# MLP RMSNorm row scale moved from the normalised input to the FF1 output, with ReLU and square exchanged between VectorE and ScalarE

A Trainium2 kernel in raw Bass, reviewed for correctness before it was run.

## The reference

~~~python
import jax, jax.numpy as jnp
from jax import lax
import numpy as np
D_MODEL = 1024
BATCH = 1
SEQ = 512
DEPTH = 1
HEAD_DIM = 64
SB_HEADS = 8
SA_HEADS = 8
SA_KV_HEADS = 2
IDX_HEADS = 8
IDX_DIM = 32
TOPK_MAX = 256
Q_BLOCK = 128
D_FF = 4 * D_MODEL
EPS = 1e-6
SB_W = SB_HEADS * HEAD_DIM
SA_QW = SA_HEADS * HEAD_DIM
SA_KVW = SA_KV_HEADS * HEAD_DIM
IDX_QW = IDX_HEADS * IDX_DIM
SPLIT_SIZES = (SB_W, SB_W, SB_W, SA_QW, SA_KVW, SA_KVW, IDX_QW, IDX_DIM, IDX_HEADS, D_MODEL, D_MODEL)
PROJ_W = SB_W * 3 + SA_QW + 2 * SA_KVW + IDX_QW + IDX_DIM + IDX_HEADS + 2 * D_MODEL
kernel_name = "hybrid_stickbreak_dsa_gated_block"
def _rmsnorm(x, g):
    xf = x.astype(jnp.float32)
    xf = xf * lax.rsqrt(jnp.mean(xf * xf, axis=-1, keepdims=True) + EPS)
    return (xf * g.astype(jnp.float32)).astype(x.dtype)
def _split_cols(p):
    offs = np.cumsum(SPLIT_SIZES)[:-1].tolist()
    return jnp.split(p, offs, axis=-1)
def _stick_breaking(q, k, v):
    B, S, H, D = q.shape
    nblk = S // Q_BLOCK
    scale = D ** -0.5
    key_pos = jnp.arange(S)
    def block(i):
        qb = lax.dynamic_slice_in_dim(q, i * Q_BLOCK, Q_BLOCK, axis=1)
        z = jnp.einsum('bthd,bshd->bhts', qb, k,
                       preferred_element_type=jnp.float32) * scale
        qpos = i * Q_BLOCK + jnp.arange(Q_BLOCK)
        causal = key_pos[None, :] < qpos[:, None]
        log_beta = jax.nn.log_sigmoid(z)
        log_1mb = jnp.where(causal, jax.nn.log_sigmoid(-z), 0.0)
        later = lax.cumsum(log_1mb, axis=3, reverse=True) - log_1mb
        attn = jnp.where(causal, jnp.exp(log_beta + later), 0.0)
        return jnp.einsum('bhts,bshd->bthd', attn.astype(v.dtype), v)
    out = lax.map(block, jnp.arange(nblk))
    return out.transpose(1, 0, 2, 3, 4).reshape(B, S, H * D)
def _gather_rows(a, idx):
    return jax.vmap(lambda ab, ib: ab[ib])(a, idx)
def _dsa_attention(q, k, v, q_idx, k_idx, w_idx, slopes, top_k):
    B, S, Hq, D = q.shape
    Hkv = k.shape[2]
    G = Hq // Hkv
    Hi, Di = q_idx.shape[2], q_idx.shape[3]
    nblk = S // Q_BLOCK
    key_pos = jnp.arange(S)
    slopes_g = slopes.reshape(Hkv, G)
    def block(i):
        start = i * Q_BLOCK
        qpos = start + jnp.arange(Q_BLOCK)
        qb = lax.dynamic_slice_in_dim(q, start, Q_BLOCK, axis=1)
        qib = lax.dynamic_slice_in_dim(q_idx, start, Q_BLOCK, axis=1)
        wb = lax.dynamic_slice_in_dim(w_idx, start, Q_BLOCK, axis=1)
        rel = jnp.einsum('bthd,bsd->bths', qib, k_idx,
                         preferred_element_type=jnp.float32) * (Di ** -0.5)
        score = jnp.einsum('bth,bths->bts', wb.astype(jnp.float32), jax.nn.relu(rel))
        score = jnp.where(key_pos[None, None, :] <= qpos[None, :, None], score, -jnp.inf)
        _, idx = lax.top_k(score, top_k)
        valid = idx <= qpos[None, :, None]
        k_sel = _gather_rows(k, idx)
        v_sel = _gather_rows(v, idx)
        qg = qb.reshape(B, Q_BLOCK, Hkv, G, D)
        s = jnp.einsum('btgrd,btkgd->btgrk', qg, k_sel,
                       preferred_element_type=jnp.float32) * (D ** -0.5)
        dist = (qpos[None, :, None] - idx).astype(jnp.float32)
        s = s - slopes_g[None, None, :, :, None] * dist[:, :, None, None, :]
        s = jnp.where(valid[:, :, None, None, :], s, -jnp.inf)
        p = jax.nn.softmax(s, axis=-1)
        o = jnp.einsum('btgrk,btkgd->btgrd', p.astype(v.dtype), v_sel)
        return o.reshape(B, Q_BLOCK, Hq * D)
    out = lax.map(block, jnp.arange(nblk))
    return out.transpose(1, 0, 2, 3).reshape(B, S, Hq * D)
def setup_inputs(seed: int = 0) -> dict:
    key = jax.random.key(seed)
    ks = jax.random.split(key, 16)
    L = DEPTH
    def nrm(k, shape, fan_in):
        return jax.random.normal(k, shape, jnp.float32) * (fan_in ** -0.5)
    def gain(k, shape):
        return 1.0 + 0.02 * jax.random.normal(k, shape, jnp.float32)
    return {
        "x": jax.random.normal(ks[0], (BATCH, SEQ, D_MODEL), jnp.float32),
        "norm_mix": gain(ks[1], (L, D_MODEL)),
        "w_in": nrm(ks[2], (L, D_MODEL, PROJ_W), D_MODEL),
        "q_norm_sb": gain(ks[3], (L, HEAD_DIM)),
        "k_norm_sb": gain(ks[4], (L, HEAD_DIM)),
        "q_norm_sa": gain(ks[5], (L, HEAD_DIM)),
        "k_norm_sa": gain(ks[6], (L, HEAD_DIM)),
        "w_branch_sb": nrm(ks[7], (L, SB_W, D_MODEL), SB_W),
        "w_branch_sa": nrm(ks[8], (L, SA_QW, D_MODEL), SA_QW),
        "w_out": nrm(ks[9], (L, D_MODEL, D_MODEL), D_MODEL),
        "norm_mlp": gain(ks[10], (L, D_MODEL)),
        "w_ff1": nrm(ks[11], (L, D_MODEL, D_FF), D_MODEL),
        "w_ff2": nrm(ks[12], (L, D_FF, D_MODEL), D_FF),
    }
def reference(x, norm_mix, w_in, q_norm_sb, k_norm_sb, q_norm_sa, k_norm_sa,
              w_branch_sb, w_branch_sa, w_out, norm_mlp, w_ff1, w_ff2):
    B, S, _ = x.shape
    top_k = min(TOPK_MAX, S // 4)
    slopes = jnp.exp2(-8.0 * jnp.arange(1, SA_HEADS + 1, dtype=jnp.float32) / SA_HEADS)
    for l in range(DEPTH):
        h = _rmsnorm(x, norm_mix[l])
        proj = h @ w_in[l]
        (q_sb, k_sb, v_sb, q_sa, k_sa, v_sa,
         q_ix, k_ix, w_ix, g_sb, g_sa) = _split_cols(proj)
        q_sb = _rmsnorm(q_sb.reshape(B, S, SB_HEADS, HEAD_DIM), q_norm_sb[l])
        k_sb = _rmsnorm(k_sb.reshape(B, S, SB_HEADS, HEAD_DIM), k_norm_sb[l])
        v_sb = v_sb.reshape(B, S, SB_HEADS, HEAD_DIM)
        o_sb = _stick_breaking(q_sb, k_sb, v_sb)
        q_sa = _rmsnorm(q_sa.reshape(B, S, SA_HEADS, HEAD_DIM), q_norm_sa[l])
        k_sa = _rmsnorm(k_sa.reshape(B, S, SA_KV_HEADS, HEAD_DIM), k_norm_sa[l])
        v_sa = v_sa.reshape(B, S, SA_KV_HEADS, HEAD_DIM)
        q_ix = q_ix.reshape(B, S, IDX_HEADS, IDX_DIM)
        w_ix = w_ix * (IDX_HEADS ** -0.5)
        o_sa = _dsa_attention(q_sa, k_sa, v_sa, q_ix, k_ix, w_ix, slopes, top_k)
        merged = (jax.nn.sigmoid(g_sb) * (o_sb @ w_branch_sb[l])
                  + jax.nn.sigmoid(g_sa) * (o_sa @ w_branch_sa[l]))
        x = x + merged @ w_out[l]
        h2 = _rmsnorm(x, norm_mlp[l])
        x = x + jnp.square(jax.nn.relu(h2 @ w_ff1[l])) @ w_ff2[l]
    return x
_drawn_inputs = setup_inputs
def setup_inputs(seed=0):
    import zlib
    import numpy as np
    out = dict(_drawn_inputs(seed))
    spreads = {}
    factors = {'q_norm_sb': 8.0, 'k_norm_sb': 8.0, 'q_norm_sa': 8.0, 'k_norm_sa': 8.0, 'norm_mlp': 3.367}
    for name, (base, spread) in spreads.items():
        noise = np.random.default_rng([zlib.crc32(name.encode()), seed]).standard_normal(out[name].shape)
        drawn = base * np.exp(spread * noise) if base else spread * noise
        out[name] = __import__('jax').numpy.asarray(drawn.astype(out[name].dtype))
    for name, factor in factors.items():
        out[name] = (out[name] * factor).astype(out[name].dtype)
    return out
~~~

## The kernel before

This version passed the check below.

Parts that the change does not touch are left out, as marked.

~~~python
from contextlib import ExitStack
import concourse.bass as bass
from concourse import mybir
ALU = mybir.AluOpType
ACT = mybir.ActivationFunctionType
AX = mybir.AxisListType
F32 = mybir.dt.float32
F32R = mybir.dt.float32r
I32 = mybir.dt.int32
BF16 = mybir.dt.bfloat16
P = 128
S = 512
D = 1024
FF = 4 * D
TB = S // P
KD = D // P
HD = 64
SBH = 8
SAH, SAKV = 8, 2
GQ = SAH // SAKV
IXH, IXD = 8, 32
TOPK = min(256, S // 4)
EPS = 1e-6
MASKED = -1e30
TAKEN = -3e38
C_QSB, C_KSB, C_VSB, C_QSA, C_KVI = 0, 512, 1024, 1536, 2048
C_KW = 2560
C_GATE = 2600
RAW, CUT, SLAB = 4, 2, 2048
GROUPS = [C_KVI, C_QSB, C_KSB, C_QSA, C_VSB]
KVI, QSB, KSB, QSA, VSB = range(5)
SL_PROJ = 0
SL_GATE = SL_PROJ + 2 * len(GROUPS)
SL_BR = SL_GATE + 8
SL_OUT = SL_BR + 4
SL_FF = SL_OUT + 4
FG = 8
A11, S2, A12, S1, S4, S3, A22 = range(7)
HI = [A11, A12, S1, S2, S3, S4, A22]
LAST_BANK = [0, 1, 4, 5, 6, 7, 2, 3]
ZCOL = [0, 512, 1024, 896]
ZW = 1280
WARM = (2, 7)
def block_kernel(nc, x, norm_mix, w_in, q_norm_sb, k_norm_sb, q_norm_sa, k_norm_sa,
                 w_branch_sb, w_branch_sa, w_out, norm_mlp, w_ff1, w_ff2, out):
    ctx = ExitStack()
    with ctx:
        def sb(name, shape, dt, where=ctx):
            return where.enter_context(nc.sbuf_tensor(name, shape, dt))
        def sem(name):
            return ctx.enter_context(nc.semaphore(name))
# ... lines 52 to 116 left out
        SQ = 8
# ... lines 118 to 120 left out
        h11, h21, h12, h22 = (t[:, :, a:a + 256] for t in (hid_e, hid_o) for a in (0, 256))
        sums = qo_sb[:, 4:8, :].rearrange("p q (j t) -> p q j t", j=2)
        sum_of = {S1: sums[:, 0], S2: sums[:, 1], S3: sums[:, 2], S4: sums[:, 3]}
        left = {A11: h11, A12: h12, A22: h22, **sum_of}
        left_hi, left_lo = (t[:, 0:7, :].rearrange("p q (j t) -> p q j t", j=2) for t in (a_hi, a_lo))
        raw_f, raw_w = [raw[:, (SL_FF + j) % RAW, :] for j in (0, 1)], [raw[:, (SL_FF + j) % RAW, :] for j in (2, 3)]
        b11, b12, b21, b22 = (r.rearrange("p (j n c) -> p n j c", j=2, n=2)[:, n] for r in raw_w for n in (0, 1))
        def pair(t):
            return t.rearrange("p (j c) -> p j c", j=2)
        t1, t2 = (pair(qT_sa[:, 2 * j:2 * j + 2, :].rearrange("p a b -> p (a b)")) for j in (0, 1))
        t3, t4 = pair(slot(10, 2)), t2
        right = {A11: b11, S2: t2, A12: b21, S1: t1, S4: b22, S3: t3, A22: t4}
        zsum = [slot(8), slot(9)]
        home3 = [(pair(cut3_hi[:, a:a + 1024]), pair(cut3_lo[:, a:a + 1024])) for a in (0, 1024)] + [
            (pair(home_hi[:, :]), pair(home_lo[:, :]))]
        home4 = [(pair(cut_hi[:, s, a:a + 1024]), pair(cut_lo[:, s, a:a + 1024])) for s in range(2) for a in (0, 1024)]
        home = [home3[j] for j in (1, 2, 0, 1, 2, 0, 2)]
        last_right = [b11, b21, b12, b22]
        home_last = [home4[0], home4[1], home3[1], home3[0]]
        tok = [slot(0), slot(1)]
        kw_sb = slot(6)
        lg_flat = lg[:, :, :].rearrange("p a b -> p (a b)")
        q_parts = [t[:, 0:2 * S].rearrange("p (a b) -> p a b", a=2) for t in (sp_hi, sp_lo)]
        k_parts = [slot(3).bitcast(F32R), slot(4).bitcast(F32R)]
        q_in, k_in = gates[:, 8:16, :], slot(5)
# ... lines 146 to 152 left out
        MOFF = [0, 128, 384, 768]
# ... lines 154 to 159 left out
        ps = ctx.enter_context(nc.psum_tensor("ps", [P, 8 * S], F32))
# ... lines 161 to 180 left out
        ident_done = sem("ident_done")
        const_made = sem("const_made")
        const_cut = sem("const_cut")
        dist_done = sem("dist_done")
        mask0 = sem("mask0")
        gain_t = sem("gain_t")
        gain_ready = sem("gain_ready")
        kw_hi_done = sem("kw_hi_done")
        kw_cut = sem("kw_cut")
        row_sq = sem("row_sq")
        row_ready = sem("row_ready")
        row_scaled = sem("row_scaled")
        nt_done = sem("nt_done")
        nt_hi = sem("nt_hi")
        nt_cut = sem("nt_cut")
        proj_done = sem("proj_done")
        sq_done = sem("sq_done")
        ss_done = sem("ss_done")
        hr_done = sem("hr_done")
        proj_out = sem("proj_out")
        tr_done = sem("tr_done")
        tr_out = sem("tr_out")
        kix_done = sem("kix_done")
        kix_out = sem("kix_out")
        qix_hi = sem("qix_hi")
# ... lines 206 to 324 left out
        def stationary_weights(i, k, nk, col, dst, rhs_hi, rhs_lo, start, stop):
# ... lines 326 to 329 left out
            return nc.tensor.matmul(dst, w_lo, rhs_hi, start=False, stop=stop)
        def moving_weights(i, k, dst, l_hi, l_lo, start, stop):
            w_hi, w_lo = cut_slot(i, cut_hi, k, 4), cut_slot(i, cut_lo, k, 4)
            nc.tensor.matmul(dst, l_hi, w_hi, start=start, stop=False)
# ... lines 334 to 340 left out
        def _(sp):
# ... lines 342 to 378 left out
            for m in range(TB):
                sp.wait_ge(mg_cut, 4 * (m // 2) + 4)
                if m == 2:
                    sp.dma_start(mlp_gain, norm_mlp.to_broadcast([P, D])).then_inc(mlp_gain_in, 16)
                sp.dma_start(xres[:, m, :], x_d[m * P:(m + 1) * P, :]).then_inc(x2_in[m], 16)
            def load_f(n, half):
                j = (SL_FF + half) % RAW
# ... lines 386 to 402 left out
            load_f(1, 1)
            def load_round(g, f0=True, rest=True):
                if f0:
                    sp.wait_ge(f_lo, 2 * g + 3)
# ... lines 407 to 426 left out
        def _(pool):
# ... lines 428 to 475 left out
            for n in range(32):
# ... lines 477 to 485 left out
                else:
                    pool.wait_ge(bias_done, n)
                    pool.tensor_scalar(bias, sa_bias[(n - 1) % 4][:, 0:w], 2.0 ** (sa_head(n - 1) - sa_head(n)), None,
                                       ALU.mult).then_inc(bias_done, 1)
            for f in range(8):
                pool.wait_ge(br_out, 8 * (f // 4) + 4 + f % 4 + 1)
# ... lines 492 to 494 left out
            def left_low(g, q):
                pool.wait_ge(l_hi, 7 * g + HI.index(q) + 1)
                return pool.tensor_tensor(left_lo[:, q], left[q], left_hi[:, q].bitcast(F32), ALU.subtract).then_inc(l_lo, 1)
            def left_parts(g, first=False):
                if not first:
                    pool.wait_ge(l_lo, 7 * g)
                    pool.wait_ge(s_made, 4 * g)
                pool.wait_ge(f1_sq, 4 * g + 4)
                pool.tensor_tensor(sum_of[S1], h21, h22, ALU.add).then_inc(s_made, 1)
                left_low(g, A11)
                pool.wait_ge(s_made, 4 * g + 1)
                pool.tensor_tensor(sum_of[S2], sum_of[S1], h11, ALU.subtract).then_inc(s_made, 1)
                left_low(g, S2)
                pool.tensor_tensor(sum_of[S3], h11, h21, ALU.subtract).then_inc(s_made, 1)
                pool.wait_ge(s_made, 4 * g + 2)
                pool.tensor_tensor(sum_of[S4], h12, sum_of[S2], ALU.subtract).then_inc(s_made, 1)
                for q in (A12, S1, S4, S3, A22):
                    left_low(g, q)
# ... lines 513 to 515 left out
            for c in range(4):
                pool.wait_ge(hid_hi, c + 1)
                pool.tensor_tensor(left_lo[:, c], pair(hid[:, c, :]), left_hi[:, c].bitcast(F32), ALU.subtract).then_inc(hid_lo, 1)
        @block.scalar
        def _(act):
            A = nc.scalar.activation
            def norm_square(m, src, junk):
                A(junk, src, ACT.Square, accum_out=row_ss[:, m:m + 1]).then_inc(row_sq, 1)
            def norm_hi(u, dst):
                m, hf = divmod(u % 8, 2)
                act.wait_ge(nt_done, u + 1)
                A(dst[:, 4 * hf:4 * hf + 4, m * P:(m + 1) * P],
                  bank(4 + u % 2).rearrange("p (a b) -> p a b", a=4), ACT.Copy).then_inc(nt_hi, 1)
            def act_half(i):
                act.wait_ge(half_in[i], 16)
                A(cut_slot(i, cut_hi, 0, 2), raw[:, i, 0:SLAB // 2], ACT.Copy).then_inc(half_hi, 1)
            nc.scalar.preload_act_table_set("natural_log_exp_and_others")
            for m in range(TB):
# ... lines 534 to 552 left out
            act.wait_ge(gain_t, 1)
            A(gain[:, :], bank(7, 0, 4), ACT.Copy).then_inc(gain_ready, 1)
            act.wait_ge(gain_ready, 1)
            for j in (0, 2):
                A(gain[:, j:j + 1], gain[:, j:j + 1], ACT.Copy, scale=HD ** -0.5).then_inc(gain_ready, 1)
            act.wait_ge(kw_in, 16)
            A(kw_hi, kw_raw, ACT.Copy).then_inc(kw_hi_done, 1)
            def square(n):
                g, m = divmod(n, TB)
                act.wait_ge(proj_done, n + 1)
                if n >= 1:
                    act.wait_ge(ss_done, n)
                w = P if g == KVI else S
                A(slot(2)[:, 0:w], bank(m, 0, w), ACT.Square).then_inc(sq_done, 1)
            def turned(n):
                g, m = divmod(n, TB)
                act.wait_ge(tr_done, n + 1)
                b, t = 4 + n % 2, slice(m * P, (m + 1) * P)
                if g == KVI:
                    A(k_sa[:, t], bank(b, 0, P), ACT.Copy, scale=gain[:, 3:4])
                    A(q_parts[0][:, :, t], bank(b, P, 3 * P).rearrange("p (a b) -> p a b", a=2),
                      ACT.Copy).then_inc(qix_hi, 1)
                else:
                    dst, gj = {QSB: (q_sb, 0), KSB: (kT_sb, 1), QSA: (qT_sa, 2)}[g]
                    A(dst[:, :, t], bank(b).rearrange("p (a b) -> p a b", a=4), ACT.Copy,
                      scale=gain[:, gj:gj + 1]).then_inc(tr_out, 1)
            def index_start():
                act.wait_ge(wT_done, 1)
                A(w_tok[:, :, :], bank(7, 0, TB * IXH).rearrange("p (a b) -> p a b", a=TB), ACT.Copy,
                  scale=IXH ** -0.5).then_inc(w_ready, 1)
                act.wait_ge(ix_stacked, 20 * 16)
                A(q_stack[:, 0:4, :], q_in[:, 0:4, :], ACT.Copy).then_inc(ix_ready, 1)
            def index_relus(part):
                for u in range(4 * part, 4 * part + 4):
                    w = (u // 8 + 2) * P
                    act.wait_ge(rel_done, u + 1)
                    if u >= 2:
                        act.wait_ge(score_done, u - 1)
                    A(rel[u % 2][:, 0:w], bank(6 + u % 2, 0, w), ACT.Relu, scale=IXD ** -0.5).then_inc(relu_done, 1)
            for g in range(5):
                if g == KVI:
# ... lines 594 to 616 left out
            def decay(h):
# ... lines 618 to 622 left out
                act.wait_ge(act_self, 2 * h + 1)
                A(buf, buf, ACT.Exp, scale=-1.0).then_inc(act_self, 1)
            def log_of_decay(h):
                buf = lg[:, h % 2, :]
                act.wait_ge(act_self, 2 * h + 2)
                A(buf, buf, ACT.Ln, bias=1.0).then_inc(ln_done, 1)
            def gate_out(f):
                act.wait_ge(gate_done, f + 1)
                A(gates[:, f, :], bank(7), ACT.Exp, scale=-1.0).then_inc(gate_exp, 1)
            glns = [0]
            def gate_sigmoid(f):
# ... lines 634 to 636 left out
                act.wait_ge(gate_ln, glns[0])
                A(gates[:, f, :], gates[:, f, :], ACT.Exp, scale=-1.0).then_inc(gsb_ready if f < 8 else gsa_ready, 1)
            for c in range(SBH // 2):
                if c:
# ... lines 641 to 652 left out
            for n in range(32 + 2):
# ... lines 654 to 658 left out
                if n >= 2:
# ... lines 660 to 666 left out
                    A(pT[u % 2][:, q % 2, 0:b + 1, q % 4 // 2, :],
                      bank(2 + q % 2, 0, (b + 1) * P).rearrange("p (a b) -> p a b", b=P), ACT.Copy).then_inc(pt_out, 1)
                    if q % 4 == 3 and q < 31:
                        gate_out(8 + q // 4)
# ... lines 671 to 679 left out
            for c in range(8):
                if c == 4:
                    act.wait_ge(osa_out, 8)
                A(b_hi[:, c, :], (oT_sb if c < 4 else qT_sa)[:, c % 4, :], ACT.Copy).then_inc(o_hi, 1)
            gate_out(15)
            gate_sigmoid(15)
            act_cut(SL_BR + 1)
            for q in range(4):
                if q < 4:
                    act_cut(SL_BR + 2 + q)
                if q % 2:
                    for j in range(4):
                        f = 4 * (q // 2) + j
                        act.wait_ge(mg_sum, f + 1)
                        A(a_hi[:, f, :], gates[:, f, :], ACT.Copy).then_inc(mg_hi, 1)
            act_cut(SL_OUT + 2)
            act_cut(SL_OUT + 3)
            def f_high(n, half):
                act.wait_ge(*ff_arrived(half, n))
                A(ff_slab(n, half)[0], raw_f[half], ACT.Copy).then_inc(f_hi, 1)
            f_high(0, 0)
            for m in range(TB + 1):
                if m < TB:
                    act.wait_ge(wo_out, 4 + m + 1)
                    act.wait_ge(row_sq, TB + m)
                    norm_square(TB + m, xres[:, m, :], slot(14, 2))
                if m >= 1:
                    norm_hi(8 + 2 * (m - 1), b_hi)
                    norm_hi(9 + 2 * (m - 1), b_hi)
            def relu(n, c, first=False):
                act.wait_ge(f1_done, 4 * n + c + 1)
                if not first:
                    act.wait_ge(s_made, 4 * (n - 1) + (3 if c % 2 == 0 else 4))
                    act.wait_ge(l_lo, 7 * (n - 1) + (1 if c % 2 == 0 else 7))
                A(hid[:, c, :], bank(6 + c % 2), ACT.Relu).then_inc(f1_relu, 1)
            def left_high(n, q, first=False):
                if q in (A11, A12, A22):
                    act.wait_ge(f1_sq, 4 * n + 4)
                else:
                    act.wait_ge(s_made, 4 * n + q_made[q])
                if not first:
                    act.wait_ge(prod_done, prod_end(n - 1, q))
                A(left_hi[:, q], left[q], ACT.Copy).then_inc(l_hi, 1)
            q_made = {S1: 1, S2: 2, S3: 3, S4: 4}
            t_turn = {S1: 1, S3: 2, S2: 3, A22: 4}
            home_of = {A11: (-1, S1), S2: (-1, A22), A12: (-1, S3), S1: (0, A11), S4: (0, S2), S3: (0, A12), A22: (0, S4)}
            def right_high(g, q, first=False):
# ... lines 727 to 730 left out
                if first and q in (A11, A12):
                    act.wait_ge(f1_done, 2)
                elif not (first and q == S2):
                    back, user = home_of[q]
                    act.wait_ge(prod_done, prod_end(g + back, user))
                A(home[q][0], right[q], ACT.Copy).then_inc(r_hi, 1)
            def hidden_high(c):
                act.wait_ge(f1_sq, 4 * (FG - 1) + c + 1)
                act.wait_ge(prod_done, prod_end(FG - 2, c))
                A(left_hi[:, c], pair(hid[:, c, :]), ACT.Copy).then_inc(hid_hi, 1)
            def last_high(u):
                act.wait_ge(*ff_arrived(2 + u % 2, FG - 1))
                if u < 2:
                    act.wait_ge(f1_done, 4 * (FG - 1) + 2)
                else:
                    act.wait_ge(prod_done, prod_end(FG - 2, (S1, S3)[u - 2]))
                A(home_last[u][0], last_right[u], ACT.Copy).then_inc(last_hi, 1)
            act.wait_ge(wo_done, 8)
            f_high(0, 1)
            relu(0, 0, first=True)
            relu(0, 1, first=True)
            f_high(1, 0)
            relu(0, 2, first=True)
            right_high(0, A11, first=True)
            relu(0, 3, first=True)
            left_high(0, A11, first=True)
            def act_round(g, first=False, final=False):
                right_high(g, S2, first)
                for q in (A12, S1, S2):
                    left_high(g, q, first)
                right_high(g, A12, first)
                act.wait_ge(f1_done, 4 * g + 4)
                f_high(g + 1, 1)
                relu(g + 1, 0)
                for q in (S3, S4, A22):
                    left_high(g, q, first)
                right_high(g, S1)
                right_high(g, S4)
                if final:
                    hidden_high(0)
                relu(g + 1, 1)
            def act_round_end(g):
                act.wait_ge(f1_done, 4 * (g + 1) + 2)
                f_high(g + 2, 0)
                right_high(g, S3)
                relu(g + 1, 2)
                right_high(g, A22)
                right_high(g + 1, A11)
                relu(g + 1, 3)
                left_high(g + 1, A11)
            def act_last_end(g):
                last_high(0)
                hidden_high(1)
                right_high(g, S3)
                relu(g + 1, 2)
                last_high(1)
                last_high(2)
                hidden_high(2)
                right_high(g, A22)
                last_high(3)
                relu(g + 1, 3)
                hidden_high(3)
            act_round(0, first=True)
            act_round_end(0)
            with act.Fori(1, FG - 2) as g:
                act_round(g)
                act_round_end(g)
            act_round(FG - 2, final=True)
            act_last_end(FG - 2)
        @block.vector
        def _(dve):
            count = [0]
            def link(ins):
# ... lines 804 to 806 left out
            V = nc.vector
# ... lines 808 to 812 left out
            V.tensor_copy(mask_b, mask_f).then_inc(const_cut, 1)
            def norm_scale(m, dst, src, g):
                dve.wait_ge(row_ready, m + 1)
                V.scalar_tensor_tensor(out=dst, in0=src, scalar=row_r[:, m:m + 1], in1=g,
                                       op0=ALU.mult, op1=ALU.mult).then_inc(row_scaled, 1)
            def norm_lo(u, hi, lo):
                m, hf = divmod(u % 8, 2)
# ... lines 820 to 845 left out
            def topk_steps():
                for b in range(1, TB):
                    dve.wait_ge(causal_done, b)
                    for r in range(TOPK // 8):
# ... lines 850 to 852 left out
                        yield
                    V.tensor_scalar(topmask[b], topmask[b], TAKEN * 0.5, MASKED, ALU.is_gt, ALU.mult).then_inc(mask_ready, 1)
                    yield
            steps = topk_steps()
# ... lines 857 to 867 left out
            def head_scaled(n):
# ... lines 869 to 877 left out
                if g == QSA:
                    V.tensor_tensor(tok[n % 2].rearrange("p (r g d) -> p g r d", g=2, d=HD),
                                    bank(m).rearrange("p (g r d) -> p g r d", g=2, d=HD),
                                    r.rearrange("p (g r) -> p g r", g=2).unsqueeze(3).to_broadcast([P, 2, 4, HD]),
                                    ALU.mult).then_inc(proj_out, 1)
                else:
                    V.tensor_tensor(tok[n % 2][:, 0:nh * HD].rearrange("p (h d) -> p h d", d=HD),
                                    bank(m, 0, nh * HD).rearrange("p (h d) -> p h d", d=HD),
                                    r.unsqueeze(2).to_broadcast([P, nh, HD]), ALU.mult).then_inc(proj_out, 1)
            def index_scores(part):
                for u in range(4 * part, 4 * part + 4):
# ... lines 889 to 891 left out
                    if h == 0:
                        V.tensor_scalar(topmask[b], src, wgt, None, ALU.mult).then_inc(score_done, 1)
                    else:
                        dve.wait_ge(score_done, u)
                        V.scalar_tensor_tensor(out=topmask[b], in0=src, scalar=wgt, in1=topmask[b],
                                               op0=ALU.mult, op1=ALU.add).then_inc(score_done, 1)
            for g in range(5):
                if g == KVI:
# ... lines 900 to 994 left out
            for n in range(2, 32 + 2):
# ... lines 996 to 1002 left out
                link(V.reciprocal(rcp_l[:, j:j + 1], sum_p[:, j:j + 1]))
                V.tensor_scalar(sa_s[j][:, 0:w], sa_s[j][:, 0:w], rcp_l[:, j:j + 1], None, ALU.mult).then_inc(pn_done, 1)
                topk(0 if n < 8 else 1 if n < 20 else 60)
                if n % 8 in (5, 6) and n < 32:
# ... lines 1007 to 1015 left out
            for q in range(4):
                dve_cut(SL_BR + 2 + q)
                dve.wait_ge(*((gsb_ready, 8) if q % 2 == 0 else (gsa_ready, 4 * (q // 2) + 4)))
                for j in range(4):
                    f = 8 * (q % 2) + 4 * (q // 2) + j
                    dve.wait_ge(br_done, 4 * q + j + 1)
                    V.tensor_tensor(gates[:, f, :], bank(4 * (q % 2) + j), gates[:, f, :], ALU.mult).then_inc(br_out, 1)
                if q % 2:
                    for j in range(4):
# ... lines 1025 to 1032 left out
            for m in range(TB):
                dve.wait_ge(x2_in[m], 16)
                dve.wait_ge(wo_done, m + 1)
                add_to_x(0, m).then_inc(wo_out, 1)
            dve_cut(SL_OUT + 3)
            def f_low(n, half):
                dve.wait_ge(f_hi, 2 * n + half + 1)
                hi, lo = ff_slab(n, half)
                V.tensor_tensor(lo, raw_f[half], hi.bitcast(F32), ALU.subtract).then_inc(f_lo, 1)
            f_low(0, 0)
            for m in range(TB + 1):
                if m < TB:
                    dve.wait_ge(wo_done, 4 + m + 1)
                    add_to_x(1, m).then_inc(wo_out, 1)
                    if m == 0:
                        dve.wait_ge(mlp_gain_in, 16)
                    norm_scale(TB + m, xn2[m % 2], xres[:, m, :], mlp_gain)
                if m >= 1:
                    norm_lo(2 * (TB + m) - 2, b_hi, b_lo)
                    norm_lo(2 * (TB + m) - 1, b_hi, b_lo)
            def square(n, c):
                dve.wait_ge(f1_relu, 4 * n + c + 1)
                V.scalar_tensor_tensor(out=hid[:, c, :], in0=bank(6 + c % 2), scalar=0.0, in1=hid[:, c, :],
                                       op0=ALU.max, op1=ALU.mult).then_inc(f1_sq, 1)
            def right_low(g, q):
                dve.wait_ge(r_hi, 7 * g + q + 1)
                hi, lo = home[q]
                V.tensor_tensor(lo, right[q], hi.bitcast(F32), ALU.subtract).then_inc(r_lo, 1)
            def t1_t3(g, first=False):
                if not first:
                    dve.wait_ge(r_lo, 7 * (g - 1) + 6)
                    dve.wait_ge(t_made, 4 * (g - 1) + 4)
                dve.wait_ge(*ff_arrived(2, g))
                V.tensor_tensor(t1, b12, b11, ALU.subtract).then_inc(t_made, 1)
                dve.wait_ge(*ff_arrived(3, g))
                V.tensor_tensor(t3, b22, b12, ALU.subtract).then_inc(t_made, 1)
# ... lines 1069 to 1077 left out
            BANK = {A11: 0, A12: 0, S2: 2, S3: 2, A22: 2, S1: 4, S4: 4}
            PART = {A12: (0, 0), S1: (2, 1), S4: (0, 1), S3: (2, 1), A22: (2, 0)}
            WROTE = {A11: (-1, S2), S2: (0, A11), A12: (-1, A12), S1: (-1, S3), S4: (-1, S4), S3: (0, S1), A22: (-1, A22)}
# ... lines 1081 to 1093 left out
                            add = V.tensor_tensor(zsum[t], src, zsum[t], ALU.add)
                    else:
                        m, n = PART[q]
                        part = xres[:, m + t, n * 512:(n + 1) * 512]
                        add = V.tensor_tensor(part, src, part, ALU.add)
                    add.then_inc(drained, 1)
            def add_z(m, n, drains):
                for t in range(2):
                    dve.wait_ge(drained, drains + t + 1)
                    part = xres[:, m + t, n * 512:(n + 1) * 512]
                    V.tensor_tensor(part, part, zsum[t], ALU.add).then_inc(z_added, 1)
            f_low(0, 1)
            square(0, 0)
            square(0, 1)
            t1_t3(0, first=True)
            t2_made(0, first=True)
            f_low(1, 0)
            square(0, 2)
            right_low(0, A11)
            square(0, 3)
            def dve_round(g, first=False):
                right_low(g, S2)
                right_low(g, A12)
                square(g + 1, 0)
                drain(g, A11, first)
                drain(g, S2, first)
                right_low(g, S1)
                t4_made(g)
                f_low(g + 1, 1)
                right_low(g, S4)
                square(g + 1, 1)
                drain(g, A12, first)
                right_low(g, S3)
                drain(g, S1, first)
            def dve_round_end(g, first=False):
                f_low(g + 2, 0)
                t1_t3(g + 1)
                square(g + 1, 2)
                drain(g, S4, first)
                right_low(g, A22)
                drain(g, S3, first)
                t2_made(g + 1)
                right_low(g + 1, A11)
                square(g + 1, 3)
                drain(g, A22, first)
            def last_low(u):
                dve.wait_ge(last_hi, u + 1)
                hi, lo = home_last[u]
                V.tensor_tensor(lo, last_right[u], hi.bitcast(F32), ALU.subtract).then_inc(last_lo, 1)
            def dve_last_end(g):
                last_low(0)
                square(g + 1, 2)
                last_low(1)
                drain(g, S4)
                last_low(2)
                right_low(g, A22)
                drain(g, S3)
                add_z(0, 1, 14 * g + 2 * S4)
                last_low(3)
                add_z(2, 1, 14 * g + 2 * S3)
                add_z(2, 0, 14 * g + 2 * S3)
                square(g + 1, 3)
                drain(g, A22, last=True)
                for u in range(8):
                    n, m = divmod(u, TB)
                    part = xres[:, m, n * 512:(n + 1) * 512]
                    dve.wait_ge(last_done, u + 1)
                    dve.wait_ge(drained, 14 * g + 14)
                    dve.wait_ge(z_added, 6)
                    V.tensor_tensor(part, bank(LAST_BANK[u]), part, ALU.add).then_inc(x_final, 1)
            dve.wait_ge(wo_out, 8)
            dve_round(0, first=True)
            dve_round_end(0, first=True)
            with dve.Fori(1, FG - 2) as g:
# ... lines 1168 to 1172 left out
        def _(pe):
            T = nc.tensor
            def norm_turn(m, src):
                pe.wait_ge(row_scaled, m + 1)
                for hf in range(2):
                    u = 2 * m + hf
                    if u >= 2:
                        pe.wait_ge(nt_cut, u - 1)
                    for k in range(4):
                        t = T.transpose(bank(4 + u % 2, k * P, (k + 1) * P),
                                        src[:, (4 * hf + k) * P:(4 * hf + k + 1) * P], ident[:, :])
                    t.then_inc(nt_done, 1)
            def keep_warm(n):
                for _ in range(n):
# ... lines 1187 to 1195 left out
            def slab_ready(i):
                pe.wait_ge(lo_done, i + 1)
            def project_part(g, half, m, between=None, first=False):
                for k in range(4):
                    kk, t = 4 * half + k, slice(m * P, (m + 1) * P)
# ... lines 1201 to 1238 left out
            project_part(KVI, 0, 0, first=True)
            project_part(KVI, 1, 0, first=True).then_inc(proj_done, 1)
            for m in range(1, TB):
                pe.wait_ge(nt_cut, 2 * m + 2)
# ... lines 1243 to 1248 left out
                if m == 2:
                    pe.wait_ge(gains_in, 64)
                    T.transpose(bank(7, 0, 4), gain_rows[:, :], ident[0:4, 0:4]).then_inc(gain_t, 1)
            pe.wait_ge(kw_cut, 1)
            for k in range(KD):
# ... lines 1254 to 1262 left out
            def index_logits(u):
# ... lines 1264 to 1266 left out
                T.matmul(bank(6 + u % 2, 0, (b + 1) * P), q_stack[:, h, b * P:(b + 1) * P],
                         k_stack[:, 0:(b + 1) * P], start=True, stop=True).then_inc(rel_done, 1)
            for g in range(1, 5):
                if g == KSB:
                    index_weights()
                project(g, 0, g == KSB)
                project(g, 1, g == KSB)
            def zt(h, i, t0=None):
                t0 = i if t0 is None else t0
                a = 3 * (h % 2) * S + ZCOL[i]
# ... lines 1277 to 1324 left out
            def sa_scores(pair):
# ... lines 1326 to 1328 left out
                for g in range(SAKV):
                    p = slice(64 * g, 64 * g + 64)
                    T.matmul(bank(g, 0, (b + 1) * P), qT_sa[p, r, b * P:(b + 1) * P],
                             k_sa[p, 0:(b + 1) * P], start=True, stop=True).then_inc(s_done, 1)
            pe.wait_ge(const_cut, 1)
            pe.wait_ge(tr_out, 16)
# ... lines 1335 to 1416 left out
            for m in range(2):
                pe.wait_ge(wo_out, m + 1)
                out_part(1, 0, m)
            slab_ready(SL_OUT + 3)
            for m in range(TB):
                if m >= 2:
                    pe.wait_ge(wo_out, m + 1)
                    out_part(1, 0, m)
                out_part(1, 1, m).then_inc(wo_done, 1)
                if m >= 1:
                    norm_turn(TB + m - 1, xn2[(m - 1) % 2])
            def ff1_part(n, c, a, b):
                w_hi, w_lo = ff_slab(n, c // 2)
                dst = bank(6 + c % 2, a, b)
                for k in range(KD):
                    w = slice(256 * k + (c % 2) * P, 256 * k + (c % 2) * P + P)
                    T.matmul(dst, w_hi[:, w], b_hi[:, k, a:b], start=(k == 0), stop=False)
                    T.matmul(dst, w_hi[:, w], b_lo[:, k, a:b], start=False, stop=False)
                    mm = T.matmul(dst, w_lo[:, w], b_hi[:, k, a:b], start=False, stop=(k == KD - 1))
                return mm
            def ff1(n, c, a=0):
                if c % 2 == 0:
                    pe.wait_ge(f_lo, 2 * n + c // 2 + 1)
                pe.wait_ge(f1_sq, 4 * n + c - 1)
                ff1_part(n, c, a, S).then_inc(f1_done, 1)
            BANK = {A11: 0, A12: 0, S2: 2, S3: 2, A22: 2, S1: 4, S4: 4}
            BEFORE = {A11: (-1, A12), S2: (-1, A22), S1: (-1, S4), A12: (0, A11), S4: (0, S1), S3: (0, S2), A22: (0, S3)}
            def product(g, q, first=False):
                hi, lo = home[q]
                pe.wait_ge(r_lo, 7 * g + q + 1)
                pe.wait_ge(l_lo, 7 * g + q + 1)
                opens = q in (A11, S2, S1, S3)
                back, before = BEFORE[q]
                for t in range(2):
                    if not (first and back):
                        pe.wait_ge(drained, 14 * (g + back) + 2 * before + t + 1)
                    for j in range(2):
                        l_h, l_l = (part[:, q, j, t * P:(t + 1) * P] for part in (left_hi, left_lo))
                        dst = bank(BANK[q] + t)
                        T.matmul(dst, l_h, hi[:, j, :], start=opens and j == 0, stop=False, skip_group_check=True)
                        T.matmul(dst, l_h, lo[:, j, :], start=False, stop=False, skip_group_check=True)
                        mm = T.matmul(dst, l_l, hi[:, j, :], start=False, stop=(j == 1), skip_group_check=True)
                    mm.then_inc(prod_done, 1)
            pe.wait_ge(f_lo, 1)
            pe.wait_ge(nt_cut, 12)
            ff1_part(0, 0, 0, 256)
            norm_turn(TB + 3, xn2[1])
            ff1_part(0, 1, 0, 256)
            pe.wait_ge(nt_cut, 16)
            ff1_part(0, 0, 256, S).then_inc(f1_done, 1)
            ff1_part(0, 1, 256, S).then_inc(f1_done, 1)
            ff1(0, 2)
            ff1(0, 3)
            pe.wait_ge(wo_out, 8)
            def pe_round(g, first=False):
                ff1(g + 1, 0)
                product(g, A11, first)
                product(g, S2, first)
                ff1(g + 1, 1)
                product(g, A12, first)
                product(g, S1, first)
                ff1(g + 1, 2)
                product(g, S4, first)
                product(g, S3, first)
                ff1(g + 1, 3)
                product(g, A22, first)
            pe_round(0, first=True)
            with pe.Fori(1, FG - 1) as g:
                pe_round(g)
            held = 14 * (FG - 2)
            for u in range(8):
                n, m = divmod(u, TB)
                dst = bank(LAST_BANK[u])
                if u in (4, 5):
                    pe.wait_ge(f1_sq, 4 * (FG - 1) + u - 1)
                else:
                    pe.wait_ge(drained, held + 2 * {0: A12, 2: A22, 4: S4}[LAST_BANK[u] // 2 * 2] + u % 2 + 1)
                for c in range(4):
                    if u == 0:
                        pe.wait_ge(hid_lo, c + 1)
                    if c < 2:
                        pe.wait_ge(last_lo, 2 * n + c + 1)
                    l_h, l_l = (part[:, c, m // 2, m % 2 * P:m % 2 * P + P] for part in (left_hi, left_lo))
                    hi, lo = (w[:, c // 2, :] for w in home_last[2 * n + c % 2])
                    T.matmul(dst, l_h, hi, start=(c == 0), stop=False)
                    T.matmul(dst, l_h, lo, start=False, stop=False)
                    mm = T.matmul(dst, l_l, hi, start=False, stop=(c == 3))
                mm.then_inc(last_done, 1)
_INS = ["x", "norm_mix", "w_in", "q_norm_sb", "k_norm_sb", "q_norm_sa", "k_norm_sa",
        "w_branch_sb", "w_branch_sa", "w_out", "norm_mlp", "w_ff1", "w_ff2"]
_OUTS = [((1, S, D), "float32")]
def kernel(**inputs):
# ... lines 1509 to 1514 left out
    for name in _INS:
        a = _np.ascontiguousarray(inputs[name])
        arrays[f"in_{name}_dram"] = a
        args.append(nc.dram_tensor(f"in_{name}_dram", a.shape, _mybir.dt.from_np(a.dtype), kind="ExternalInput").ap())
    for i, (shape, dtype) in enumerate(_OUTS):
        dt = _mybir.dt.from_np(_np.dtype(dtype))
        args.append(nc.dram_tensor(f"out_{i}_dram", shape, dt, kind="ExternalOutput").ap())
# ... lines 1522 to 1526 left out
~~~

## The change

The MLP input is now only multiplied by the gain before it is transposed and cut, so transposes no longer wait for the row statistics. The per-token factor is spread over all partitions by one matmul of a constant matrix with `diag(row_r)`, and VectorE applies it together with the ReLU as it empties each FF1 bank. ScalarE then squares the hidden tile in place. FF1 can reuse its PSUM bank once the VectorE ReLU is done, without waiting for the square.

~~~diff
--- before.py
+++ after.py
@@ -129,8 +129,9 @@
             return t.rearrange("p (j c) -> p j c", j=2)
         t1, t2 = (pair(qT_sa[:, 2 * j:2 * j + 2, :].rearrange("p a b -> p (a b)")) for j in (0, 1))
         t3, t4 = pair(slot(10, 2)), t2
         right = {A11: b11, S2: t2, A12: b21, S1: t1, S4: b22, S3: t3, A22: t4}
+        token_diag, token_r = qT_sa[:, 0, :], dist
         zsum = [slot(8), slot(9)]
         home3 = [(pair(cut3_hi[:, a:a + 1024]), pair(cut3_lo[:, a:a + 1024])) for a in (0, 1024)] + [
             (pair(home_hi[:, :]), pair(home_lo[:, :]))]
         home4 = [(pair(cut_hi[:, s, a:a + 1024]), pair(cut_lo[:, s, a:a + 1024])) for s in range(2) for a in (0, 1024)]
@@ -189,8 +190,11 @@
         kw_cut = sem("kw_cut")
         row_sq = sem("row_sq")
         row_ready = sem("row_ready")
         row_scaled = sem("row_scaled")
+        diag_made = sem("diag_made")
+        token_r_done = sem("token_r_done")
+        token_r_out = sem("token_r_out")
         nt_done = sem("nt_done")
         nt_hi = sem("nt_hi")
         nt_cut = sem("nt_cut")
         proj_done = sem("proj_done")
@@ -705,14 +709,11 @@
                     norm_square(TB + m, xres[:, m, :], slot(14, 2))
                 if m >= 1:
                     norm_hi(8 + 2 * (m - 1), b_hi)
                     norm_hi(9 + 2 * (m - 1), b_hi)
-            def relu(n, c, first=False):
-                act.wait_ge(f1_done, 4 * n + c + 1)
-                if not first:
-                    act.wait_ge(s_made, 4 * (n - 1) + (3 if c % 2 == 0 else 4))
-                    act.wait_ge(l_lo, 7 * (n - 1) + (1 if c % 2 == 0 else 7))
-                A(hid[:, c, :], bank(6 + c % 2), ACT.Relu).then_inc(f1_relu, 1)
+            def hidden_square(n, c):
+                act.wait_ge(f1_relu, 4 * n + c + 1)
+                A(hid[:, c, :], hid[:, c, :], ACT.Square).then_inc(f1_sq, 1)
             def left_high(n, q, first=False):
                 if q in (A11, A12, A22):
                     act.wait_ge(f1_sq, 4 * n + 4)
                 else:
@@ -746,50 +747,52 @@
                     act.wait_ge(prod_done, prod_end(FG - 2, (S1, S3)[u - 2]))
                 A(home_last[u][0], last_right[u], ACT.Copy).then_inc(last_hi, 1)
             act.wait_ge(wo_done, 8)
             f_high(0, 1)
-            relu(0, 0, first=True)
-            relu(0, 1, first=True)
+            act.wait_ge(token_r_done, 1)
+            A(token_r[:, :], bank(4), ACT.Copy, scale=-1.0).then_inc(token_r_out, 1)
+            hidden_square(0, 0)
+            hidden_square(0, 1)
             f_high(1, 0)
-            relu(0, 2, first=True)
+            hidden_square(0, 2)
             right_high(0, A11, first=True)
-            relu(0, 3, first=True)
+            hidden_square(0, 3)
             left_high(0, A11, first=True)
             def act_round(g, first=False, final=False):
                 right_high(g, S2, first)
                 for q in (A12, S1, S2):
                     left_high(g, q, first)
                 right_high(g, A12, first)
                 act.wait_ge(f1_done, 4 * g + 4)
                 f_high(g + 1, 1)
-                relu(g + 1, 0)
+                hidden_square(g + 1, 0)
                 for q in (S3, S4, A22):
                     left_high(g, q, first)
                 right_high(g, S1)
                 right_high(g, S4)
                 if final:
                     hidden_high(0)
-                relu(g + 1, 1)
+                hidden_square(g + 1, 1)
             def act_round_end(g):
                 act.wait_ge(f1_done, 4 * (g + 1) + 2)
                 f_high(g + 2, 0)
                 right_high(g, S3)
-                relu(g + 1, 2)
+                hidden_square(g + 1, 2)
                 right_high(g, A22)
                 right_high(g + 1, A11)
-                relu(g + 1, 3)
+                hidden_square(g + 1, 3)
                 left_high(g + 1, A11)
             def act_last_end(g):
                 last_high(0)
                 hidden_high(1)
                 right_high(g, S3)
-                relu(g + 1, 2)
+                hidden_square(g + 1, 2)
                 last_high(1)
                 last_high(2)
                 hidden_high(2)
                 right_high(g, A22)
                 last_high(3)
-                relu(g + 1, 3)
+                hidden_square(g + 1, 3)
                 hidden_high(3)
             act_round(0, first=True)
             act_round_end(0)
             with act.Fori(1, FG - 2) as g:
@@ -1045,16 +1048,25 @@
                     dve.wait_ge(wo_done, 4 + m + 1)
                     add_to_x(1, m).then_inc(wo_out, 1)
                     if m == 0:
                         dve.wait_ge(mlp_gain_in, 16)
-                    norm_scale(TB + m, xn2[m % 2], xres[:, m, :], mlp_gain)
+                    if m >= 2:
+                        dve.wait_ge(nt_done, 2 * (TB + m) - 2)
+                    dve.wait_ge(wo_out, TB + m + 1)
+                    V.tensor_tensor(xn2[m % 2], xres[:, m, :], mlp_gain, ALU.mult).then_inc(row_scaled, 1)
                 if m >= 1:
                     norm_lo(2 * (TB + m) - 2, b_hi, b_lo)
                     norm_lo(2 * (TB + m) - 1, b_hi, b_lo)
-            def square(n, c):
-                dve.wait_ge(f1_relu, 4 * n + c + 1)
-                V.scalar_tensor_tensor(out=hid[:, c, :], in0=bank(6 + c % 2), scalar=0.0, in1=hid[:, c, :],
-                                       op0=ALU.max, op1=ALU.mult).then_inc(f1_sq, 1)
+                    dve.wait_ge(row_ready, TB + m)
+                    V.tensor_scalar(token_diag[:, (m - 1) * P:m * P], ident[:, :], row_r[:, TB + m - 1:TB + m], None,
+                                    ALU.mult).then_inc(diag_made, 1)
+            def relu(n, c, first=False):
+                dve.wait_ge(f1_done, 4 * n + c + 1)
+                if not first:
+                    dve.wait_ge(s_made, 4 * (n - 1) + (3 if c % 2 == 0 else 4))
+                    dve.wait_ge(l_lo, 7 * (n - 1) + (1 if c % 2 == 0 else 7))
+                V.scalar_tensor_tensor(out=hid[:, c, :], in0=bank(6 + c % 2), scalar=0.0, in1=token_r[:, :],
+                                       op0=ALU.max, op1=ALU.mult).then_inc(f1_relu, 1)
             def right_low(g, q):
                 dve.wait_ge(r_hi, 7 * g + q + 1)
                 hi, lo = home[q]
                 V.tensor_tensor(lo, right[q], hi.bitcast(F32), ALU.subtract).then_inc(r_lo, 1)
@@ -1102,48 +1114,49 @@
                     dve.wait_ge(drained, drains + t + 1)
                     part = xres[:, m + t, n * 512:(n + 1) * 512]
                     V.tensor_tensor(part, part, zsum[t], ALU.add).then_inc(z_added, 1)
             f_low(0, 1)
-            square(0, 0)
-            square(0, 1)
+            dve.wait_ge(token_r_out, 1)
+            relu(0, 0, first=True)
+            relu(0, 1, first=True)
             t1_t3(0, first=True)
             t2_made(0, first=True)
             f_low(1, 0)
-            square(0, 2)
+            relu(0, 2, first=True)
             right_low(0, A11)
-            square(0, 3)
+            relu(0, 3, first=True)
             def dve_round(g, first=False):
                 right_low(g, S2)
                 right_low(g, A12)
-                square(g + 1, 0)
+                relu(g + 1, 0)
                 drain(g, A11, first)
                 drain(g, S2, first)
                 right_low(g, S1)
                 t4_made(g)
                 f_low(g + 1, 1)
                 right_low(g, S4)
-                square(g + 1, 1)
+                relu(g + 1, 1)
                 drain(g, A12, first)
                 right_low(g, S3)
                 drain(g, S1, first)
             def dve_round_end(g, first=False):
                 f_low(g + 2, 0)
                 t1_t3(g + 1)
-                square(g + 1, 2)
+                relu(g + 1, 2)
                 drain(g, S4, first)
                 right_low(g, A22)
                 drain(g, S3, first)
                 t2_made(g + 1)
                 right_low(g + 1, A11)
-                square(g + 1, 3)
+                relu(g + 1, 3)
                 drain(g, A22, first)
             def last_low(u):
                 dve.wait_ge(last_hi, u + 1)
                 hi, lo = home_last[u]
                 V.tensor_tensor(lo, last_right[u], hi.bitcast(F32), ALU.subtract).then_inc(last_lo, 1)
             def dve_last_end(g):
                 last_low(0)
-                square(g + 1, 2)
+                relu(g + 1, 2)
                 last_low(1)
                 drain(g, S4)
                 last_low(2)
                 right_low(g, A22)
@@ -1151,9 +1164,9 @@
                 add_z(0, 1, 14 * g + 2 * S4)
                 last_low(3)
                 add_z(2, 1, 14 * g + 2 * S3)
                 add_z(2, 0, 14 * g + 2 * S3)
-                square(g + 1, 3)
+                relu(g + 1, 3)
                 drain(g, A22, last=True)
                 for u in range(8):
                     n, m = divmod(u, TB)
                     part = xres[:, m, n * 512:(n + 1) * 512]
@@ -1436,9 +1449,9 @@
                 return mm
             def ff1(n, c, a=0):
                 if c % 2 == 0:
                     pe.wait_ge(f_lo, 2 * n + c // 2 + 1)
-                pe.wait_ge(f1_sq, 4 * n + c - 1)
+                pe.wait_ge(f1_relu, 4 * n + c - 1)
                 ff1_part(n, c, a, S).then_inc(f1_done, 1)
             BANK = {A11: 0, A12: 0, S2: 2, S3: 2, A22: 2, S1: 4, S4: 4}
             BEFORE = {A11: (-1, A12), S2: (-1, A22), S1: (-1, S4), A12: (0, A11), S4: (0, S1), S3: (0, S2), A22: (0, S3)}
             def product(g, q, first=False):
@@ -1462,8 +1475,10 @@
             ff1_part(0, 0, 0, 256)
             norm_turn(TB + 3, xn2[1])
             ff1_part(0, 1, 0, 256)
             pe.wait_ge(nt_cut, 16)
+            pe.wait_ge(diag_made, TB)
+            T.matmul(bank(4), ones_f, token_diag, start=True, stop=True).then_inc(token_r_done, 1)
             ff1_part(0, 0, 256, S).then_inc(f1_done, 1)
             ff1_part(0, 1, 256, S).then_inc(f1_done, 1)
             ff1(0, 2)
             ff1(0, 3)
@@ -1479,17 +1494,18 @@
                 product(g, S4, first)
                 product(g, S3, first)
                 ff1(g + 1, 3)
                 product(g, A22, first)
+            pe.wait_ge(token_r_out, 1)
             pe_round(0, first=True)
             with pe.Fori(1, FG - 1) as g:
                 pe_round(g)
             held = 14 * (FG - 2)
             for u in range(8):
                 n, m = divmod(u, TB)
                 dst = bank(LAST_BANK[u])
                 if u in (4, 5):
-                    pe.wait_ge(f1_sq, 4 * (FG - 1) + u - 1)
+                    pe.wait_ge(f1_relu, 4 * (FG - 1) + u - 1)
                 else:
                     pe.wait_ge(drained, held + 2 * {0: A12, 2: A22, 4: S4}[LAST_BANK[u] // 2 * 2] + u % 2 + 1)
                 for c in range(4):
                     if u == 0:
~~~

## The check

The check is the build for the chip, then a run in the instruction-level simulator with its race detector on. The run must end, and the outputs must be finite and agree with the reference within bounds. The ways it can end:

A. it passes
B. a data race: two accesses to the same memory (SBUF, PSUM or DRAM) that nothing orders, a PSUM bank conflict among them
C. a semaphore race: a wait that different increments can meet, or an increment or clear that is not ordered with a wait and can change what the wait sees
D. deadlock or hang: instructions wait on each other for ever, whether the build finds the cycle, the simulator stops, or the run times out
E. NaN or inf turns up in an output or on the way
F. wrong values: finite, but they differ from the reference by more than the check allows
G. a read of memory that was never written or still holds another tile's data, or an access out of bounds
H. the build refuses the kernel: no space, an operand or instruction that the hardware rules do not allow, or a check of the builder such as low-precision accumulation
I. the chip stops the program with an error

## The review, before the run

**Algebra.** `token_diag[:, (m-1)*P:m*P]` receives `ident * row_r[:, TB+m-1]`. The matmul with a constant matrix puts r[t] in column t of every partition, and FF1 output is [ff, token], so the layout fits. r > 0, so max(z,0)·r equals relu(z·r). The sign from `scale=-1.0` disappears in the square, so only the magnitude of `ones_f` matters. The hi/lo cut has the same relative error on an unscaled row.

**xn2.** The multiply waits on its own add, `wo_out >= TB+m+1`. Reuse waits for `nt_done >= 2*(TB+m)-2`: 10 at m=2 and 12 at m=3, exactly the counts after `norm_turn(TB+m-2)`. The lost `row_ready` wait is harmless, since `f_low(0, 0)` has already ordered VectorE behind earlier ScalarE work. `diag_made` gets 4 increments and PE waits for `TB`.

**token_diag against t1.** Both lie in `qT_sa`. VectorE waits `token_r_out >= 1` before `relu(0, 0)`, which precedes `t1_t3(0)`. That count follows the matmul that reads the diagonal. Earlier `qT_sa` readers are behind `wo_done`.

**Bank 4.** The last transposes (u=14, 15) are emptied at `nt_cut >= 16`, waited before the matmul. ScalarE reads the bank, and PE waits `token_r_out` before `pe_round(0)`, where S1 opens bank 4. FF1 uses only banks 6 and 7.

**Banks 6 and 7.** Only `relu` reads the FF1 outputs in them now. `ff1(n, c)` waits `f1_relu >= 4n+c-1`, which is relu(n, c-2). In the tail, u=4 and u=5 wait for 4·7+3 and 4·7+4, the last users of the two banks.

**hid.** relu(n, even) waits `s_made` 4(n-1)+3 and `l_lo` 7(n-1)+1, covering A11, S1, S2 and S3. The odd chunks wait for 4 and 7, covering S4, A12 and A22. Each `l_lo` implies its `l_hi`, so ScalarE reads are covered too. Pool, `left_high` and `hidden_high` wait for `f1_sq`, now incremented after the in-place square.

**Weight slabs.** `f_high(1, 0)` used to follow a ReLU that waited for `f1_done`. It now follows `hidden_square(0, 1)`, whose `f1_relu >= 2` implies `f1_done >= 2`. Later calls keep explicit `f1_done` waits.

**Deadlock.** The start runs diag_made, token matmul, ScalarE copy, relu(0,0), square(0,0) with no back edge. In round g, relu(g+1,0) needs left highs only through S2, which ScalarE issues before hidden_square(g+1,0). relu(g+1,1) needs `l_lo` 7g+7; its A22 high follows hidden_square(g+1,0), which needs only relu(g+1,0). right_low(S1) and right_low(S4) need highs issued before hidden_square(g+1,1). right_low(A22) follows relu(g+1,2), while its high follows hidden_square(g+1,2). In the last round, last_low(1) comes after relu(7,2), matching last_high(1) after the square. No cycle appears.

**Semaphores.** `f1_done`, `f1_relu` and `f1_sq` each have one producer engine, in order, up to 32 counts.

**Hardware rules.** `scalar_tensor_tensor` has one PSUM input. The matmul output is 512 fp32 columns, one bank, as the Trainium skill's PSUM page requires. Square is already used by the first norm.

**Least trust.** Definitions outside the shown lines: `ones_f` and `dist`. `ones_f` must still hold a unit-magnitude [128,128] fp32 matrix this late; if it is staging for a rounded copy in reused scratch, values go wrong. `dist` must be fp32, 512 wide, defined before the alias line, and not overlaid in the MLP. Its Pool readers finish before ScalarE overwrites it, through `bias_done` and the later PE waits. The deliberate `scale=-1.0` suggests the constant's contents were known, and `token_r[:, :]` is used like a standalone tensor.

Chances: A 0.70, B 0.06, C 0.01, D 0.04, E 0.01, F 0.10, G 0.02, H 0.05, I 0.01.

Forecast: A

## The result

The version passed the check.

## An earlier try

An earlier version of this change failed with a data race:

~~~text
RaceCondition: Single-core race (core 0)
READ(gates) without proper synchronization with prior op WRITE(gates) which is DVE instruction #427, but this READ is only synchronized with DVE instructions through #425.
Prior Instruction I-2431 : DVE TensorTensor wait:S[wo_done]>=5 out=[dt.float32@gates_set+512:[[8192, 128], [1, 512]]] in=[dt.float32@ps_set:[[4096, 128], [1, 512]], dt.float32@gates_set+512:[[8192, 128], [1, 512]]] op=AluOpType.add  update:S[wo_out]++1
Current Instruction I-2433 : DVE TensorTensor wait:S[mlp_gain_in]>=16 out=[dt.float32@gates_set+4096:[[8192, 128], [1, 1024]]] in=[dt.float32@gates_set:[[8192, 128], [1, 1024]], dt.float32@gates_set+6144:[[8192, 128], [1, 1024]]] op=AluOpType.mult  update:S[row_scaled]++1
~~~

From that version to this one:

~~~diff
--- before.py
+++ after.py
@@ -1045,18 +1045,19 @@
             f_low(0, 0)
             for m in range(TB + 1):
                 if m < TB:
                     dve.wait_ge(wo_done, 4 + m + 1)
                     add_to_x(1, m).then_inc(wo_out, 1)
                     if m == 0:
                         dve.wait_ge(mlp_gain_in, 16)
                     if m >= 2:
                         dve.wait_ge(nt_done, 2 * (TB + m) - 2)
+                    dve.wait_ge(wo_out, TB + m + 1)
                     V.tensor_tensor(xn2[m % 2], xres[:, m, :], mlp_gain, ALU.mult).then_inc(row_scaled, 1)
                 if m >= 1:
                     norm_lo(2 * (TB + m) - 2, b_hi, b_lo)
                     norm_lo(2 * (TB + m) - 1, b_hi, b_lo)
                     dve.wait_ge(row_ready, TB + m)
                     V.tensor_scalar(token_diag[:, (m - 1) * P:m * P], ident[:, :], row_r[:, TB + m - 1:TB + m], None,
                                     ALU.mult).then_inc(diag_made, 1)
             def relu(n, c, first=False):
                 dve.wait_ge(f1_done, 4 * n + c + 1)
~~~

## Which parts matter

Each of these was run through the same check:

- the change without its part at lines 1440 to 1491 (from `pe.wait_ge(f1_sq, 4 * n + c - 1)`) of the kernel before: deadlocked ("DeadlockException: Deadlock detected! / simulate(): machine quiescent with 56 timeline(s) still parked — deadlock: /   core 0 I-1231: parked on SemWait { wait: SyncWait { sync_type: semaphore, id: 141, ant_name: Some("token_r_done"), wait_mode: sem_ge_imm, wait_value: Some(1), wait_reg: None }, receive_overhead_ns: 8 }")

## Why

**Add before multiply, decided by a run.** In the kernel before, `norm_scale` waited `row_ready`. That count plausibly follows ScalarE's `norm_square`, which waits `act.wait_ge(wo_out, 4 + m + 1)`. The line that raises `row_ready` is left out. So the old wait also put VectorE's add into `xres` before its own read of `xres`.

The new multiply needs no row statistic, so that wait went, and the hidden order went with it. The earlier try raced there: the add with `wait:S[wo_done]>=5` (4+m+1 with m=0) against the multiply with `wait:S[mlp_gain_in]>=16`, which only m=0 waits on. Both are VectorE instructions.

The one line that separates that try from the passing version is `dve.wait_ge(wo_out, TB + m + 1)`. `add_to_x(0, m)` raises `wo_out` to 1..4 and `add_to_x(1, m)` to 5..8. For m=0..3 the wait asks for 5..8, exactly the add just issued. `TB + m` would miss that add. That value is not run.

**The token matmul, shown to be needed.** In code order PE issues `T.matmul(bank(4), ones_f, token_diag, ...)` before the second halves of `ff1_part(0, 0)` and `ff1_part(0, 1)`. ScalarE waits `token_r_done` after `f_high(0, 1)` and before `hidden_square(0, 0)`. VectorE waits `token_r_out` before `relu(0, 0)`. With the PE part removed nothing raises `token_r_done`, and the tool shows an instruction parked on it. That run took out the whole PE part, so it does not test the `f1_relu` waits or the PE wait on `token_r_out` separately.

**Diagonal over `t1`.** `token_diag` is `qT_sa[:, 0, :]`, part of `t1`. PE reads it, raises `token_r_done`, ScalarE raises `token_r_out`, and VectorE waits for that before `relu(0, 0)`, ahead of `t1_t3(0, first=True)`. Moving `t1_t3` above that wait could let it overwrite the diagonal under the matmul (not run).

**Bank 4.** `nt_cut >= 16` precedes the matmul, so the last transposes have been cut. The ScalarE copy must end before S1 opens the bank. `pe.wait_ge(token_r_out, 1)` says so. By reading, `ff1(0, 2)` already implies it: it waits `f1_relu >= 1`, and `relu(0, 0)` waits `token_r_out`. Whether the explicit wait is needed is not run.

**FF1 banks.** VectorE's `relu` is now the only reader of the FF1 outputs in banks 6 and 7, and the square works in SBUF. The final adds on VectorE read the same two banks at u=4 and u=5, after FF1 is done with them. `ff1(n, c)` waits `f1_relu >= 4n+c-1`, the count after `relu(n, c-2)`, which used the same bank.

**`hid`.** Each chunk is written by `relu`, squared in place after `f1_relu`, and read after `f1_sq`. The next overwrite waits for `s_made` and `l_lo`. Those waits moved to VectorE together with the write. Leaving them on ScalarE would have let `relu` overwrite a chunk that Pool still reads (not run).

**Numbers.** The row factor is positive, so max(z, 0)·r equals relu(z·r). A sign left by `scale=-1.0` vanishes in the square. The contents of `ones_f` and the home of `dist` are in lines left out, and only the passing run vouches for them.

## On a chip

No chip run is shown. The Trainium skill's page "VectorE: DVE Perf Modes" says that back-to-back Vector instructions with no semaphore can read stale data on trn2, so the added `wo_out` wait may matter there as well as to the race detector. Whether this pair would read stale data on a chip is not run. The silicon's rounding in the diagonal matmul and any gain in speed are open, and nothing shown settles them.

## The review in hindsight

The forecast was right. The deciding step was "The multiply waits on its own add, `wo_out >= TB+m+1`": it treats a same-engine read after write as needing a semaphore, and the earlier try raced exactly where that line was missing. The review also found the token chain to have no back edge, and the run without the PE part shows that ScalarE does hang on `token_r_done` when the matmul is gone.

One step holds only together with the wait on the add named just before it. "The lost `row_ready` wait is harmless, since `f_low(0, 0)` has already ordered VectorE behind earlier ScalarE work" considers only earlier ScalarE work. The order that mattered was VectorE's own add before its own multiply, which the old wait apparently carried through `norm_square`. Without the `wo_out` line the loss was not harmless, so the two sentences belong together.

Leaving a real share of doubt on `ones_f` and `dist` was fair, because their definitions are in lines left out.

## What to carry to other kernels

When a change removes a wait because its value is no longer needed, list every order that the wait carried, including orders between two instructions of the same engine. A read after a write on VectorE needs an explicit drain or a semaphore order on the write's completion, by its own wait or, as `row_ready` apparently gave here, through another engine. Where it is its own wait, check that the count includes the write just issued. When a new value passes through several engines, check that its producer is issued, on its own engine, before any instruction of that engine that waits on the chain.
